# A change to a kernel

A Trainium2 kernel in Tile. Each change is traced through the code before it is run; then its result is given, and at the end why.

## The inputs

From the reference program:

~~~python
D_MODEL = 1024
BATCH = 1
SEQ = 256
DEPTH = 1
DEC_BATCH = 8
DEC_SEQ = 4
PAST_LEN = 2048
PAGE_SIZE = 128
N_META = 16
D_MIX = D_MODEL
NORM_EPS = 1e-6
GLA_WIDTH = D_MIX // 2
GLA_HEADS = 4
GLA_QK = GLA_WIDTH // 2
GLA_DK = GLA_QK // GLA_HEADS
GLA_DV = GLA_WIDTH // GLA_HEADS
GLA_GATE_RANK = 16
GLA_GATE_NORM = 16.0
GLA_CHUNK = 64
GLA_COLS = 2 * GLA_QK + 2 * GLA_WIDTH + GLA_GATE_RANK
RWKV_WIDTH = D_MIX - GLA_WIDTH
RWKV_HEAD = 64
RWKV_HEADS = RWKV_WIDTH // RWKV_HEAD
RWKV_DECAY_RANK = 64
RWKV_AAA_RANK = 64
RWKV_GATE_RANK = 128
RWKV_DECAY_SCALE = 0.606531
RWKV_GN_EPS = 64e-5
RWKV_COLS = 3 * RWKV_WIDTH + RWKV_DECAY_RANK + RWKV_AAA_RANK + RWKV_GATE_RANK
IN_COLS = GLA_COLS + RWKV_COLS
N_GROUPS = 4
EXPERTS_PER_GROUP = 8
N_EXPERTS = N_GROUPS * EXPERTS_PER_GROUP
TOP_K_INNER = 2
D_EXPERT = 512
kernel_name = 'hymba_gla_rwkv7_hmoe_step'
F32 = jnp.float32
~~~

The reference program's inputs, by name, type and shape:

~~~text
x_prompt: float32 [1, 256, 1024]
x_sample: float32 [8, 4, 1024]
state_gla: float32 [1, 8, 4, 64, 128]
state_rwkv: float32 [1, 8, 8, 64, 64]
state_shift: float32 [1, 8, 1792]
meta_tokens: float32 [16, 1024]
norm_mix: float32 [1, 1024]
w_in: float32 [1, 1024, 3344]
gla_gate_w2: float32 [1, 16, 256]
gla_gate_b: float32 [1, 256]
gla_norm: float32 [1, 128]
rwkv_mu: float32 [1, 1792]
rwkv_w0: float32 [1, 512]
rwkv_w2: float32 [1, 64, 512]
rwkv_a0: float32 [1, 512]
rwkv_a2: float32 [1, 64, 512]
rwkv_g2: float32 [1, 128, 512]
rwkv_kk: float32 [1, 512]
rwkv_ka: float32 [1, 512]
rwkv_rk: float32 [1, 8, 64]
rwkv_ln_w: float32 [1, 512]
rwkv_ln_b: float32 [1, 512]
w_out: float32 [1, 1024, 1024]
norm_ffn: float32 [1, 1024]
router_group_w: float32 [1, 1024, 4]
router_group_b: float32 [1, 4]
router_expert_w: float32 [1, 4, 1024, 8]
router_expert_b: float32 [1, 4, 8]
moe_w1: float32 [1, 32, 1024, 512]
moe_w3: float32 [1, 32, 1024, 512]
moe_w2: float32 [1, 32, 512, 1024]
norm_final: float32 [1024]
~~~

## The kernel

This version passes the check below. Parts that the changes do not touch are left out, as marked.

~~~python
from contextlib import ExitStack
import numpy as np
import concourse.bass as bass
import concourse.tile as tile
from concourse import mybir
from concourse.bass import ds
from concourse._compat import with_exitstack
F32 = mybir.dt.float32
F32R = mybir.dt.float32r
U8 = mybir.dt.uint8
BF16 = mybir.dt.bfloat16
AF = mybir.ActivationFunctionType
ALU = mybir.AluOpType
PSUM = bass.MemoryType.PSUM
P = 128
D = 1024
KT = D // P
NP = 272
NS = 8
LS = 4
T = NP + NS * LS
TP = 320
NCH = 5
NE = 32
FE = 512
CAP = 64
SET, MOST = 4, 4
DYN = NE - SET
UNITS = [range(e, e + 4) for e in (0, *range(SET + MOST, NE, 4))] + [range(e, e + 2) for e in range(SET, SET + MOST, 2)]
FOURS = len(UNITS) - MOST // 2
GROUPS = [range(0, 1), range(1, 3), range(3, 7), range(7, 9)]
PACE = {1: (3, 3, 2), 4: (1, 2, 1), 5: (1, 2, 1)}
GN = 16.0
DECAY = 0.606531
_PRM = {}
# ... lines 36 to 40 left out
NPRM = _off
_CST = {}
_off = 0
for _n, _w in (("ident", 128), ("bones", 128), ("sm", 128), ("smt", 128), ("seg", 9)):
    _CST[_n] = (_off, _off + _w)
    _off += _w
NCST = _off
NLEV = 6
LEVELS = (16, 8, 4, 2, 1, 0)
def _segments():
    return np.array([0] * 16 + [1 + i // LS for i in range(NS * LS)])
def _constants():
    c = np.zeros((P, NCST), np.float32)
    def put(name, a):
        lo, hi = _CST[name]
        c[: a.shape[0], lo:hi] = a
    put("ident", np.eye(P))
    blk = np.arange(P) // 64
    put("bones", (blk[:, None] == blk[None, :]).astype(np.float32))
# ... lines 60 to 65 left out
    same = (seg[:, None] == seg[None, :]) & (seg[:, None] >= 0)
    put("smt", (m & same[s, t]).astype(np.float32))
    sg = (seg[np.arange(P) % 64][:, None] == np.arange(9)[None, :]).astype(np.float32)
    put("seg", sg)
    lev = np.zeros((P, 2, NLEV, 32), np.float32)
    j = np.arange(32)[:, None]
    i = np.arange(32)[None, :]
    for n, mm in enumerate(LEVELS):
        if mm:
            ok = (j // (2 * mm) == i // (2 * mm)) & (j % (2 * mm) < mm) & (i % (2 * mm) >= mm)
        else:
            ok = j == i
        for q in range(4):
            lev[32 * q:32 * q + 32, 0, n] = ok
        for q in range(2):
            a, b = seg[32 * q + np.arange(32)][:, None], seg[32 * q + np.arange(32)][None, :]
            lev[32 * q:32 * q + 32, 1, n] = ok & (a == b) & (a >= 0)
    ns = {}
    starts = [NP + LS * b for b in range(NS)]
    for name, first in (("nsr", [0, 64, 128, 192, 256]), ("nsg", [0, 128, 256])):
        n = np.ones(T, np.float32)
        n[first + starts] = 0
        ns[name] = np.broadcast_to(n, (P, T))
    rt = np.zeros((P, 128 + CAP + 12), np.float32)
    rt[:, 0:128] = np.arange(P)[:, None] < np.arange(P)[None, :]
    rt[:, 128:128 + CAP] = np.arange(CAP) + 1
    rt[:, 128 + CAP:] = [4, 3, 2, 1, 8, 7, 6, 5, 4, 3, 2, 1]
    return dict(cst=c, lev=lev, rt=rt, **ns)
RANK = {'decay': 0.82, 'level': 0.67, 'square': 0.1, 'norm': -0.32, 'clear': 1.55, 'units': -0.06, 'lora': 1.59, 'g2': 0.38, 'key': -0.54, 'receptance': 0.65, 'value': -0.29, 'scores': 1.72, 'inverse': -0.29, 'values': -0.76, 'keys': 1.67, 'sample_sides': -0.35, 'merge': -0.74, 'chain': 2.51, 'gates': -0.63, 'qk': -0.82, 'levels': 1.7, 'gla_values': 1.7, 'gla_gates': 1.29, 'head_norms': -0.91, 'tail_norms': 0.44, 'rwkv_samples': 2.32, 'rwkv_state': 0.69, 'gla_states': 2.02, 'gla_out': 4.49, 'gla_tail': 1.89, 'gla_samples': 2.51, 'project': 2.03, 'osplit': 2.69, 'wsplit': 4.94, 'oproj': -1.24, 'oproj1': -0.3, 'tokens1': -0.27, 'tokens': -0.27, 'weights': 1.66, 'router': -0.37, 'gather': 1.6, 'pair': 0.42, 'wload': 0.73, 'logits': 5.01, 'squares': -0.91, 'end': 2.71, 'group': 1.46, 'room': 0.57, 'sum': -0.49, 'shares': 1.88, 'back': 6.34, 'final': 6.23}
class Flow:
    NEAR = dict(T=0.096, V=0.123, S=0.19, G=0.224, D=0.5)
    def __init__(self):
        self.clock = dict.fromkeys("TVSGD", 0.0)
        self.jobs, self.queues, self.current = [], {}, None
        self.done = {}
        self.filler, self.passed = None, 0
        self.writes, self.reads, self.before, self.rings, self.open = {}, {}, {}, {}, {}
        self.held, self.given, self.slots, self.columns = {}, set(), {}, {}
        self.lags = {}
        self.free, self.freed = {}, 0
    def start(self, job, lag=0.0):
        self.jobs.append(job)
        self.jobs.sort(key=lambda j: self.lags.get(j, lag))
        self.queues[job], self.held[job], self.lags[job] = [], set(), lag
    def mark(self, name):
        self.queues[self.current].append(name)
    def after(self, *names):
        while not all(n in self.done for n in names):
            yield
    def tile(self, pool, shape, dt, tag=None, name=None, bufs=1):
        t = pool.tile(shape, dt, tag=tag or name, name=name, bufs=bufs)
        ring = self.rings.setdefault((id(pool), tag or name), [])
        if len(ring) >= bufs:
            self.before[t.tensor.name] = ring[-bufs]
        ring.append(t.tensor.name)
        if self.current is not None:
            self.held[self.current].add(t.tensor.name)
            self.open[t.tensor.name] = 1
        return t
    def take(self, make, tag, count, least=1):
        slots = self.slots.setdefault(tag, [None] * count)
        while True:
            free = [i for i, name in enumerate(slots) if not self.open.get(name)]
            if len(free) >= least:
                break
            yield
        i = min(free, key=lambda i: self.last(slots[i]))
        t = make(f"{tag}{i}")
        slots[i] = t.tensor.name
        return t
    def last(self, name):
        return max([0.0] + [r[4] for table in (self.writes, self.reads) for r in table.get(name, ())])
    def get(self, group):
        free = self.free.setdefault(group, [])
        while not free:
            yield
        return free.pop(0)
    def put(self, group, *room):
        self.queues[self.current].append([group, room])
    def give(self, t):
        self.held[self.current].remove(t.tensor.name)
        self.given.add(t.tensor.name)
    def release(self, *tiles):
        for t in tiles:
            for holds in (self.held[self.current], self.given):
                if t.tensor.name in holds:
                    holds.remove(t.tensor.name)
                    self.open[t.tensor.name] -= 1
    @staticmethod
    def box(ap):
        step, n = ap.ap[0]
        p = ap.offset // step if step else 0
        f = ap.offset % step if step else ap.offset
        span = sum(s * (c - 1) for s, c in list(ap.ap)[1:])
        return p, p + n, f, f + span + 1
    def ready(self, table, ap, engine):
        p0, p1, f0, f1 = self.box(ap)
        t = 0.0
        for a0, a1, b0, b1, when, by in table.get(ap.tensor.name, ()):
            if a0 < p1 and p0 < a1 and b0 < f1 and f0 < b1 and not (by == engine == "T"):
                t = max(t, when)
        return t
    def earliest(self, item, lag=0.0):
        engine, _, _, outs, ins, _ = item
# ... lines 170 to 181 left out
    def add(self, item):
        for ap in item[3] + item[4]:
            self.open[ap.tensor.name] = self.open.get(ap.tensor.name, 0) + 1
        if self.current is None:
            self.issue(item, self.earliest(item) or 0.0)
        else:
            self.queues[self.current].append(item)
    def issue(self, item, t):
        engine, price, late, outs, ins, call = item
# ... lines 191 to 195 left out
        self.clock[engine] = t + price
        end = t + price + late
        for table, aps, when in ((self.writes, outs, end), (self.reads, ins, end - late)):
            for ap in aps:
                r = table.setdefault(ap.tensor.name, [])
# ... lines 201 to 205 left out
    def step(self):
        heads, known = [], len(self.done) + self.freed
        for job in list(self.jobs):
            q = self.queues[job]
            while True:
                while q and not isinstance(q[0], tuple):
                    if isinstance(q[0], str):
                        self.done[q.pop(0)] = True
                    else:
                        group, room = q.pop(0)
                        self.free.setdefault(group, []).extend(room)
                        self.freed += 1
                if q:
# ... lines 219 to 221 left out
                self.current = None
                if over and not q:
                    self.jobs.remove(job)
                    for name in self.held.pop(job):
# ... lines 226 to 234 left out
        if heads:
            first = min(heads)
            engine = self.queues[first[3]][0][0]
            best = min((h for h in heads if self.queues[h[3]][0][0] == engine and h[0] <= first[0] + self.NEAR[engine]),
                       key=lambda h: h[1:3])
        if best is None:
            assert len(self.done) + self.freed > known, "no job can go on"
# ... lines 242 to 250 left out
    def run_until(self, *names):
        while not all(n in self.done for n in names):
            self.step()
class Engine:
    LATE = dict(T=0.213, V=0.2, S=0.35, G=0.214, D=2.0)
    def __init__(self, flow, engine, key):
        self.flow, self.engine, self.key = flow, engine, key
    def price(self, name, out, args):
# ... lines 259 to 279 left out
        def call(*args, **kw):
            aps = [a for a in list(args) + list(kw.values()) if isinstance(a, bass.AP)]
            if not aps:
                return method(*args, **kw)
            out = aps[0]
            outs = [out] + ([kw["accum_out"]] if "accum_out" in kw else [])
            ins = [a for a in aps if not any(a is o for o in outs)]
            key = self.key
            self.flow.add((key, self.price(name, out, args), self.LATE[key], outs, ins,
                           lambda: method(*args, **kw)))
        return call
@with_exitstack
def tile_step(ctx: ExitStack, tc: tile.TileContext, io):
    nc = tc.nc
    flow = Flow()
    V, S, G, PE, SP = (Engine(flow, e, k) for e, k in (
        (nc.vector, "V"), (nc.scalar, "S"), (nc.gpsimd, "G"), (nc.tensor, "T"), (nc.sync, "D")))
    start, mark, after, run_until = flow.start, flow.mark, flow.after, flow.run_until
    ctx.enter_context(tc.manual_schedule())
    def pool(stack, name, side):
        return stack.enter_context(tc.tile_pool(name=name, bufs=1, side=side, reuse_waits="tile"))
    keep = pool(ctx, "keep", "left")
    ps = ctx.enter_context(tc.tile_pool(name="ps", bufs=1, space=PSUM))
# ... lines 303 to 306 left out
    gl = pool(st_gl, "gl", "right")
    def room(tag):
        return ar if tag in ("a0", "a1", "a2", "a4", "a5", "s2", "s5") else rw
    def t10(slot, name, shape):
        return flow.tile(room(f"a{slot}"), shape, F32, tag=f"a{slot}", name=name, bufs=1)
    def t5(slot, name, shape):
        return flow.tile(room(f"s{slot}"), shape, F32, tag=f"s{slot}", name=name, bufs=1)
    def t1(name, least=1):
        return flow.take(lambda tag: flow.tile(rw, [P, TP], F32, tag=tag, name=name), "t1", 11, least)
    def bank(name, least=1):
        return flow.take(lambda tag: flow.tile(ps, [P, 512], F32, tag=tag, name=name), "b", 8, least)
    S.preload_act_table_set("natural_log_exp_and_others")
    one = keep.tile([P, 1], F32, name="one")
    V.memset(one, 1.0)
    def sigmoid(out, in_, scale=-1.0, bias=0.0):
        S.activation(out, in_, AF.Exp, scale=scale, bias=bias)
        S.activation(out, out, AF.Ln, bias=one[0:out.shape[0]])
        S.activation(out, out, AF.Exp, scale=-1.0)
    prm = keep.tile([P, NPRM], F32, name="prm")
    cst = keep.tile([P, NCST], F32, name="cst")
    xT = t10(0, "xT", [P, KT, T])
    pieces = {}
    def load_win(n):
        pieces[n] = flow.tile(ip, [P, 1024], F32, tag="win", name=f"win{n}", bufs=3)
        SP.dma_start(pieces[n], io["win"][n])
# ... lines 332 to 338 left out
    shT = flow.tile(ip, [P, 14, NS], F32, name="shT")
# ... lines 340 to 344 left out
    nsr = flow.tile(ip, [P, T], F32, name="nsr")
    SP.dma_start(nsr, io["nsr"])
    nsg = flow.tile(gl, [P, T], F32, name="nsg")
    SP.dma_start(nsg, io["nsg"])
    g2w = flow.tile(gl, [P, 256], F32, name="g2w")
    SP.dma_start(g2w, io["g2w"])
    def pr(name, j):
        lo = _PRM[name][0]
        return prm[:, lo + j:lo + j + 1]
    def cs(name):
        lo, hi = _CST[name]
        return cst[:, lo:hi]
    ident, bones = cs("ident"), cs("bones")
    def parts(tiles, src, eng):
        hi, lo = tiles
        S.copy(hi, src)
        eng.tensor_tensor(lo, src, hi.bitcast(F32), ALU.subtract)
        return hi, lo
    units, res = {}, {}
    def job_units():
        ring = []
        for n in range(27):
# ... lines 367 to 371 left out
            for i in range(2):
                if n < 13 and n % 2:
                    if n > 1:
                        yield from after(f"p{n - 2}_{i}")
                    if i == 0:
                        tag = f"a{n // 2 % 2 ^ 1}"
                        units[n] = flow.tile(room(tag), [P, 2, 1024], F32R, tag=tag, name=f"u{n}", bufs=1)
                    u = [units[n][:, z, i * 512:(i + 1) * 512] for z in range(2)]
                else:
                    yield from after(*ring[-3:-2])
                    ring.append(f"p{n}_{i}")
                    u = [flow.tile(ip, [P, 512], F32R, tag=t, name=f"{t}{n}_{i}", bufs=3) for t in ("uh", "ul")]
# ... lines 384 to 415 left out
    def inv_sqrt(out, in_, scale, eps, tmp):
        V.tensor_scalar(tmp, in_, scale, eps, op0=ALU.mult, op1=ALU.add)
        S.activation(tmp, tmp, AF.Ln)
        S.activation(out, tmp, AF.Exp, scale=-0.5)
    ones = keep.tile([P, P], F32, name="ones")
    V.memset(ones, 1.0)
    xh = flow.tile(ip, [P, KT, T], F32R, name="xh")
    xl = flow.tile(ip, [P, KT, T], F32R, name="xl")
    squares, rstd = [], []
    def job_square(q):
# ... lines 426 to 429 left out
        sq = squares[q // 2][:, q % 2]
# ... lines 431 to 438 left out
        if q == 3:
            rstdB = flow.tile(ip, [P, T], F32, name="rstdB")
# ... lines 441 to 444 left out
    def job_norm(k):
        S.activation(xh[:, k, :], xT[:, k, :], AF.Copy, scale=pr("nmix", k))
        V.scalar_tensor_tensor(xl[:, k, :], xT[:, k, :], pr("nmix", k), xh[:, k, :].bitcast(F32), op0=ALU.mult, op1=ALU.subtract)
        mark(f"x{k}")
        yield
    hp_ = flow.tile(ip, [P, 26], F32, name="hprm")
# ... lines 451 to 456 left out
    shout = flow.tile(rw, [P, 14, 9], F32, name="shout")
    def shifted(j, out):
        yield from after(f"in{j}", "shT", "rstd")
        o = res[f"in{j}"]
        V.tensor_tensor(out, o[:, :T], rstd[1], ALU.mult)
        flow.release(o)
        b = yield from t1(f"prev{j}")
        G.memset(b[:, 0:1], 0.0)
        S.activation(b[:, 1:T], out[:, 0:T - 1], AF.Copy, scale=pr("mu", j))
        S.copy(shout[:, j, :], out[:, NP - 1:T:LS])
        G.tensor_copy(b[:, NP:T:LS], shT[:, j, :])
        V.scalar_tensor_tensor(out, out, hp_[:, 12 + j:13 + j], b[:, :T], op0=ALU.mult, op1=ALU.add)
        flow.release(b)
    bones64 = flow.tile(rw, [P, P], F32, name="bones64")
    AR = t10(2, "AR", [P, 4, 2, TP])
    BK = t10(3, "BK", [P, 4, NCH, 2, 64])
    WL = flow.tile(rw, [P, 4, NCH], F32, name="WL")
    WLs = flow.tile(rw, [P, 4, NS], F32, name="WLs")
    late = {}
    def chunks(a):
        return a.rearrange("p (c t) -> p c t", c=NCH)
    def job_lora():
# ... lines 479 to 482 left out
        wa = flow.tile(ip, [P, T], F32, name="wa")
# ... lines 484 to 502 left out
    def job_g2():
        yield from after("lora3", "in9")
        g2 = flow.tile(ip, [P, T], F32, tag="wa", name="g2")
        yield from shifted(9, g2)
        sigmoid(g2, g2)
        late["g2"] = g2
        mark("g2")
# ... lines 510 to 515 left out
        V.tensor_tensor_scan(cum, nsr, sw, 0.0, op0=ALU.mult, op1=ALU.add)
# ... lines 517 to 519 left out
        S.activation(exc, exc, AF.Exp, scale=-DECAY)
        S.activation(win, cum, AF.Exp, scale=-DECAY)
        S.activation(cum, cum, AF.Exp, scale=DECAY)
# ... lines 523 to 532 left out
        sq = sqf[:, :T]
        S.activation(sq, kx, AF.Square, scale=pr("kk", p))
# ... lines 535 to 540 left out
        S.activation(sq, sq, AF.Exp, scale=-0.5)
# ... lines 542 to 546 left out
        S.activation(ta, ta, AF.Identity, scale=pr("ka", p), bias=hp_[:, 8 + p:9 + p])
# ... lines 548 to 556 left out
    def job_receptance(p):
# ... lines 558 to 562 left out
        bl = flow.tile(rw, [P, P], F32, tag="bl", name=f"bl{p}", bufs=1)
# ... lines 564 to 573 left out
    def job_value(p):
        yield from after("lora0")
        vx = late["vT"][:, p, :T]
        yield from shifted(10 + p, vx)
        mark(f"val{p}")
        yield from after(f"bon{p}", "g2")
        o = yield from bank(f"ps_g{p}")
        PE.matmul(o[:, :T], lw[:, 1, p * P:(p + 1) * P], late["g2"], start=True, stop=True)
        yield
        G.tensor_tensor(late["bon"][:, p, :], late["bon"][:, p, :], vx, ALU.mult)
        S.copy(late["gate"][:, p, :], o[:, :T])
        mark(f"gate{p}")
    sm, smt = cs("sm"), cs("smt")
    def score(o, p, q, c):
        r = slice(64 * q, 64 * q + 64)
        rhs = AR[r, p, :, 64 * c:64 * c + 64]
        PE.matmul(o, BK[r, p, c, :, :].rearrange("p a t -> p (a t)"), rhs, start=True, stop=True)
# ... lines 591 to 625 left out
    def halves(q):
        return slice(64 * q, 64 * q + 64), slice(64 * (1 - q), 64 * (1 - q) + 64)
# ... lines 628 to 673 left out
    def job_inverse():
# ... lines 675 to 696 left out
        ZZ = late["ZZ"] = t5(2, "ZZ", [P, 20, 64])
# ... lines 698 to 707 left out
        late.update(T1=T1, Zd=Zd)
# ... lines 709 to 737 left out
    SPt = flow.tile(rw, [P, 4, 2, 64], F32, name="SPt")
# ... lines 739 to 757 left out
    def pairs(a):
        return a.rearrange("p (x i) -> p x i", x=4)
    def job_chain():
        yield from after("values", "keys", "inv0", "inverse")
        Sc, ZZ, UVa, BKa, GVa = (late[n] for n in ("Sc", "ZZ", "UV", "BKa", "GV"))
        YT = late["YT"] = t5(0, "YT", [P, 4, TP])
        state = None
        for c in range(NCH):
# ... lines 766 to 826 left out
            if c < 4:
                if state is not None:
                    flow.release(state)
                state = flow.tile(rw, [P, 4, 64], F32, tag="state", name=f"state{c}", bufs=2)
# ... lines 831 to 847 left out
        yc, sq = (yield from t1(f"yc{p}")), (yield from t1(f"ysq{p}"))
# ... lines 849 to 865 left out
        def four(t):
            return t[:, 0:4 * n].rearrange("p (x t) -> p x t", x=4)
        def wide(name):
            lo = _PRM[name][0]
            return prm[:, lo:lo + 4].unsqueeze(2).to_broadcast([P, 4, n])
        PE.matmul(four(o), bones64, YT[:, :, w], start=True, stop=True)
        yield
        yc, sq = (yield from t1("yct")), (yield from t1("ysqt"))
# ... lines 874 to 945 left out
    qT = flow.tile(gl, [P, 2, TP], F32, name="qT")
    kT = flow.tile(gl, [P, 2, TP], F32, name="kT")
    bT = flow.tile(gl, [P, 2, TP], F32, name="bT")
    Vt = flow.tile(ip, [P, 3, 512], F32, name="Vt")
    sg = flow.tile(gl, [P, 4, T], F32, name="sg")
    levt = flow.tile(gl, [P, 2, NLEV, 32], U8, name="levt")
    def g1(name):
        return flow.take(lambda tag: flow.tile(gl, [P, T], F32, tag=tag, name=name), "g1", 3)
# ... lines 954 to 972 left out
    def job_qk(j, out, by, name):
        yield from after(f"in{j}")
        V.scalar_tensor_tensor(out, res[f"in{j}"][:, :T], by, rstd[1], op0=ALU.mult, op1=ALU.mult)
        flow.release(res[f"in{j}"])
        mark(name)
# ... lines 978 to 992 left out
    def job_gla_gates():
        for h in range(4):
            yield from after(f"in{23 + h}")
            z = yield from g1(f"gg{h}")
            V.tensor_tensor(z, res[f"in{23 + h}"][:, :T], rstd[1], ALU.mult)
            flow.release(res[f"in{23 + h}"])
            sigmoid(sg[:, h, :], z)
            G.tensor_tensor(sg[:, h, :], z, sg[:, h, :], ALU.mult)
            flow.release(z)
            mark(f"gg{h}")
    AT = flow.tile(ip, [P, 2, 2, 2, P], F32, name="AT")
    ATt = flow.tile(gl, [P, 2, 2, 48], F32, name="ATt")
    acc = flow.tile(gl, [P, 2, 4, 32], F32, name="acc")
    accT = flow.tile(gl, [48, 2, 2, 32], F32, name="accT")
    def job_clear():
        yield from after("x7")
        for t in (qT, kT):
            G.memset(t[:, :, T:TP], 0.0)
        G.memset(Vt[:, 2, :], 0.0)
        for t in (AT, ATt, acc, accT):
            G.memset(t, 0.0)
        G.tensor_copy(levt, levf)
        mark("clear")
    ISC = 1.0 / GN
# ... lines 1017 to 1020 left out
        def hv(t):
            return t[:, 0:n].rearrange("p (n h m) -> p n h m", h=2, m=m)
# ... lines 1023 to 1089 left out
    ALL = (64, 32, 16, 8, 4, 2, 1, 0)
# ... lines 1091 to 1103 left out
    sgl = flow.tile(gl, [P, 2, NS, P], F32, name="sgl")
    ket = flow.tile(gl, [P, 3, 256], F32, name="ket")
    dl = flow.tile(gl, [P, 2, 11], F32, name="dl")
# ... lines 1107 to 1113 left out
        S.activation(dl, dl, AF.Exp, scale=ISC)
# ... lines 1115 to 1164 left out
    onesd = flow.tile(gl, [P, P], F32, name="onesd")
    V.memset(onesd, 1.0 / P)
    qs = flow.tile(gl, [P, 2, 2, 48], F32, name="qs")
    def gla_norm(o, sq, gates, heads, times, eng):
        S.activation(sq, o, AF.Square)
        yield
# ... lines 1171 to 1181 left out
    def job_gla_out(q):
# ... lines 1183 to 1192 left out
        sq = flow.tile(gl, [P, 512], F32, name="osq")
        yield from gla_norm(o, sq, sg[:, q:4:2, 0:256], slice(q, 4, 2), slice(0, 256), V)
        mark(f"gla{q}")
    def job_gla_tail():
        yield from after("AT", "gso")
        o = (yield from bank("ps_ot", 2))[:, 0:192]
        ov = o.rearrange("p (h t) -> p h t", h=4)
        for h in range(4):
            PE.matmul(ov[:, h, :], Vt[:, 2, h * P:(h + 1) * P], ATt[:, h % 2, h // 2, :], start=True, stop=True)
        so = late["gso"]
        V.tensor_tensor(so, so, o, ALU.add)
        yield from after(*[f"gg{h}" for h in range(4)])
        sq = (yield from t1("osqt"))[:, 0:192]
        yield from gla_norm(so, sq, sg[:, :, 256:T], slice(0, 4), slice(256, T), G)
        mark("glat")
# ... lines 1208 to 1289 left out
    flow.filler = job_project(range(1, 27))
    start(flow.filler, RANK["project"])
    run_until("projected1", *[f"{n}{p}" for n in ("gate", "val", "rec", "key") for p in range(4)])
    SPN = 3
    NA = 3
    rows = [P, P, T - 2 * P]
    wouts, oTs, spare = {}, [], []
    def xr(j):
        return late["xr"][:, j]
    def lasting(pool, shape, dt, tag, name, bufs=1):
        t = flow.tile(pool, shape, dt, tag=tag, name=name, bufs=bufs)
        flow.give(t)
        return t
    def whole(t):
        return t[:, 0:FE], t[:, FE:D], t
    def job_room_gl():
        yield from after("AT", "gst", "gso")
        for tag in ("qT", "kT", "bT"):
            spare.append(lasting(gl, [P, FE], F32, tag, f"room_{tag}"))
            flow.put("half", spare[-1])
# ... lines 1310 to 1323 left out
    def room_x(tag):
        t = lasting(ip, [P, KT, T], F32, tag, f"room_{tag}").rearrange("p a b -> p (a b)")
        flow.put("w", whole(t[:, 0:D]), whole(t[:, D:2 * D]))
    def job_room_scores():
        yield from after("glo0", "glo1")
        flow.put("half", *whole(lasting(ip, [P, D], F32, "AT", "room_AT"))[0:2])
    def job_room_values():
        yield from after("vm")
        t = lasting(ip, [P, D + FE], F32, "Vt", "room_Vt")
        flow.put("w", whole(t[:, 0:D]))
        flow.put("half", t[:, D:])
    def job_room_chunks():
        flat = [late[n].rearrange("p c q x i -> p (c q x i)") for n in ("UV", "BKa")] + \
            [t.rearrange("p c x i -> p (c x i)") for t in late["Sc"]]
        for i in range(2):
            yield from after(f"Y{2 * i + 1}")
            flow.put("w", *[whole(t[:, i * D:(i + 1) * D]) for t in flat])
        yield from after("chain")
        flow.put("half", *[t[:, 2 * D:] for t in flat[2:]])
        yield from after("uvs")
        flow.put("half", *[t[:, 2 * D:] for t in flat[:2]])
    def job_room_chain():
        yield from after("chain", "oT")
        t = lasting(ar, [P, 2 * D + FE], F32, "a2", "room_a2")
        flow.put("w", whole(t[:, 0:D]), whole(t[:, D:2 * D]))
        flow.put("half", t[:, 2 * D:])
        oTs.extend(lasting(ar, [P, 4, T], F32R, tag, f"oT{tag}") for tag in ("s2", "s5"))
        mark("oTs")
    def job_wload():
        for n in range(2 * KT):
            wouts[n] = yield from flow.get("half")
            SP.dma_start(wouts[n], io["wout"][n])
            mark(f"wload{n}")
    def job_osplit(k):
        yield from after("oTs", f"rwkv{k}", "rwkvt")
        parts((oTs[0][:, k], oTs[1][:, k]), late["oT"][:, k], V if k % 2 else G)
        mark(f"o{k}")
    def job_wsplit():
        for n in range(2 * KT):
            yield from after(f"wload{n}", *([f"pj{n - 3}"] if n >= 3 else ["projected1"]))
            u = [flow.tile(ip, [P, FE], F32R, tag=t, name=f"wout_{t}{n}", bufs=3) for t in ("uh", "ul")]
            units["o", n] = parts(u, wouts[n], V)
            mark(f"wo{n}")
            if n < 3 or not any(wouts[n] is t for t in spare):
                flow.put("half", wouts[n])
            else:
                mark(f"left{sum(wouts[i] is t for i in range(3, n + 1) for t in spare)}")
            flow.release(*u)
            yield
    def job_oproj(part):
        for n in range(part * KT, part * KT + KT):
            j = n % KT
            yield from after(f"wo{n}", *([] if n >= KT else ["gla0", "gla1", "glat"]))
            o = yield from bank(f"ps_op{n}")
            hi, lo = units["o", n]
            for k in range(4):
                if n >= KT:
                    yield from after(f"o{k}")
                x = [t[:, k] for t in (oTs if n >= KT else late["oG"])]
                for i, (w, a) in enumerate(((hi, 0), (hi, 1), (lo, 0))):
                    PE.matmul(o[:, :T], w[:, k * P:(k + 1) * P], x[a], start=(k + i == 0), stop=(k == 3 and i == 2))
            mark(f"pj{n}")
            yield from after("xr")
            V.tensor_tensor(xr(j), o[:, :T], xr(j), ALU.add)
            flow.release(o)
            if n >= KT:
                mark(f"hT{j}")
    weights = {}
    early = [(x, m, 3) for m in ("w1", "w3") for x in (0, 1)]
    def load_piece(t, m, x, i, number=None):
        src = io[m][x, i] if number is None else io[m][ds(number, 1), i].rearrange("o p f -> p (o f)")
        if len(t) == 3:
            SP.dma_start(t[2], src)
        else:
            for z in range(2):
                SP.dma_start(t[z], src[:, z * FE:(z + 1) * FE])
        mark(f"{m}_{x}_{i}")
    def job_weights():
# ... lines 1402 to 1406 left out
        for p, m in order:
            for i in range(4):
                for x in UNITS[p]:
                    if (x, m, i) in early:
                        continue
                    t = weights[m, x, i] = yield from flow.get("w")
                    if x >= SET and x not in numbers:
                        yield from after("numbers")
                        numbers[x] = nc.values_load(number[0:1, x - SET:x - SET + 1], engines=[mybir.EngineType.SP],
                                                    min_val=SET, max_val=NE - 1, skip_runtime_bounds_check_because=
                                                    "a sum with one term, out of the numbers of the experts")
                    load_piece(t, m, x, i, numbers.get(x))
    start(job_room_gl(), RANK["room"])
    start(job_room_in(), RANK["room"])
    start(job_room_chunks(), RANK["room"])
    start(job_room_chain(), RANK["room"])
    start(job_room_scores(), RANK["room"])
    start(job_room_values(), RANK["room"])
    start(job_wload(), RANK["wload"])
    start(job_weights(), RANK["weights"])
    for k in range(4):
        start(job_osplit(k), RANK["osplit"])
    start(job_wsplit(), RANK["wsplit"])
    for i in range(2):
        start(job_oproj(i), RANK[("oproj", "oproj1")[i]])
    run_until("rwkv_states", "gla_states", *[f"o{k}" for k in range(4)], "left3")
    st_rw.close()
    st_gl.close()
    moe = pool(ctx, "moe", "left")
    wk = pool(ctx, "wk", "right")
    hl = [[flow.tile(moe, [P, D], F32R, name=f"hl{i}{a}") for a in range(NA)] for i in range(2)]
    rtc = flow.tile(moe, [P, P + CAP + 12], F32, name="rtc")
    S.dma_start(rtc, io["rt"])
    tri, iota, first4, first8 = (rtc[:, a:b] for a, b in ((0, P), (P, P + CAP), (P + CAP, P + CAP + 4), (P + CAP + 4, P + CAP + 12)))
    comb = flow.tile(moe, [P, NA, NE], F32, name="comb")
    pos = flow.tile(moe, [P, NA, NE], F32, name="pos")
    resid = flow.tile(moe, [P, NA, NE], F32, name="resid")
    flag = flow.tile(moe, [P, 1], mybir.dt.int32, name="flag")
    pcomb = flow.tile(moe, [P, NA, NE], F32, name="pcomb")
    ppos = flow.tile(moe, [P, NA, NE], F32, name="ppos")
    number = flow.tile(moe, [P, DYN], mybir.dt.int32, name="number")
    rstd = flow.tile(moe, [P, NA, 1], F32, name="rstd")
    xgs, rooms = {}, {}
    shares = flow.tile(moe, [P, NA, len(UNITS), 5], F32, name="shares")
    def job_more_room():
        for m in GROUPS[0]:
            rooms["xg", m] = whole(lasting(wk, [P, D], F32, f"xg{m}", f"room_xg{m}"))
        for q, (pl, n) in enumerate(((moe, 4), (wk, 4))):
            for i in range(n):
                flow.put("w", whole(lasting(pl, [P, D], F32, f"w{i}", f"room_w{q}{i}")))
            flow.put("half", lasting(pl, [P, FE], F32, "half", f"room_half{q}"))
        yield from after(*[f"pj{n}" for n in range(2 * KT)])
        for i, tag in enumerate(("s2", "s5")):
            flow.release(oTs[i])
            flow.put("w", whole(lasting(ar, [P, D], F32, tag, f"room_o{i}")))
# ... lines 1462 to 1474 left out
        for t, (x, m, i) in zip(held, early):
            weights[m, x, i] = t
            load_piece(t, m, x, i)
        flow.put("w", hs[6:8], hs[8:10])
        yield from after("rstd2", *[f"hl{a}_1" for a in range(NA)])
        flow.release(late["xr"])
        room_x("xh")
        yield from after("w30")
        for i, (tag, t) in enumerate(ys):
            flow.release(t)
            flow.put("y", lasting(ip, [P, FE], F32R, tag, f"room_y{i}", 3))
        flow.put("s", *hs[2:6])
    start(job_more_room(), RANK["room"])
    rt = pool(st_rt, "rt", "left")
    rwn = flow.tile(rt, [P, KT, 36], F32, name="rwn")
    rbB = flow.tile(rt, [P, 36], F32, name="rbB")
    S.dma_start(rwn, io["rw"])
    S.dma_start(rbB, io["rb"].partition_broadcast(P))
    X = mybir.AxisListType.X
    trib, onesb = (flow.tile(rt, [P, P], BF16, name=n) for n in ("trib", "onesb"))
    V.tensor_copy(trib, tri)
    V.memset(onesb, 1.0)
    def r(name, w):
        return flow.tile(rt, [P, NA] + list(w), F32, name=name)
    def job_tokens(i, a):
        n, w = rows[a], slice(i * 512, (i + 1) * 512)
        yield from after(f"hT{4 * i}")
        o = yield from bank(f"ps_hp{i}{a}")
        for j in range(4):
            yield from after(f"hT{4 * i + j}")
            PE.transpose(o[:n, j * P:(j + 1) * P], xr(4 * i + j)[:, a * P:a * P + n], ident)
        yield
        S.copy(hl[0][a][:n, w], o[:n])
        if i:
            yield from after("oh0")
        V.tensor_tensor(hl[1][a][:n, w], o[:n], hl[0][a][:n, w].bitcast(F32), ALU.subtract)
        mark(f"hl{a}_{i}")
    def job_squares():
        sums = late["sums"] = flow.tile(rt, [P, T], F32, name="sums")
        flow.give(sums)
        for j in range(KT):
            yield from after(f"hT{j}")
            sq = sums if j == 0 else flow.tile(rt, [P, T], F32, tag="hsq", name=f"hsq{j}", bufs=2)
            S.activation(sq, xr(j), AF.Square)
            if j:
                V.tensor_tensor(sums, sums, sq, ALU.add)
                flow.release(sq)
            yield
        mark("sums")
    def job_logits():
        lo = _PRM["nffn"][0]
        V.tensor_tensor(rwn, rwn, prm[:, lo:lo + 8].unsqueeze(2).to_broadcast([P, KT, 36]), ALU.mult)
        ol = yield from bank("ps_rt")
        V.memset(ol[:, 0:NA * 36], 0.0)
        for j in range(KT):
            yield from after(f"hT{j}")
            for a in (0, 2, 1):
                PE.matmul(ol[:rows[a], a * 36:(a + 1) * 36], xr(j)[:, a * P:a * P + rows[a]], rwn[:, j, :],
                          start=(j + a == 0), stop=(j == KT - 1 and a == 1))
            yield
        late["ol"] = ol
        flow.give(ol)
        mark("raw")
    def job_rms():
        yield from after(f"hT{KT - 1}")
        os_ = yield from bank("ps_sq")
        V.memset(os_[:, 0:NA], 0.0)
        yield from after("sums")
        sums = late["sums"]
        for a, n in enumerate(rows):
            PE.matmul(os_[:n, a:a + 1], sums[:, a * P:a * P + n], ones[:, 0:1], start=True, stop=True)
        inv_sqrt(rstd[:, :, 0], os_[:, 0:NA], 1.0 / D, 1e-6, rstd[:, :, 0])
        mark("rstd2")
        yield from after("raw")
        ol = late["ol"]
        lg = r("lg", [36])
        V.tensor_tensor(lg, ol[:, 0:NA * 36].rearrange("p (a x) -> p a x", a=NA), rstd.to_broadcast([P, NA, 36]), ALU.mult)
        V.tensor_tensor(lg, lg, rbB.unsqueeze(1).to_broadcast([P, NA, 36]), ALU.add)
        flow.release(ol)
        late["lg"] = lg
        mark("logits")
    def top(out, vals, best, order):
        shape = list(out.shape)
        V.tensor_tensor(out, vals, best.to_broadcast(shape), ALU.is_equal)
        for _ in shape[2:]:
            order = order.unsqueeze(1)
        V.tensor_tensor(out, out, order.to_broadcast(shape), ALU.mult)
        m = r(f"m{out.tensor.name}", shape[2:-1] + [1])
        V.tensor_reduce(m, out, axis=X, op=ALU.max)
        V.tensor_tensor(out, out, m.to_broadcast(shape), ALU.is_equal)
    def by_group(a):
        return a.unsqueeze(3).to_broadcast([P, NA, 4, 8])
    def job_group():
        yield from after("logits")
        gmax, oh, gv = r("gmax", [1]), r("oh", [4]), late["lg"][:, :, 0:4]
        late.update(gmax=gmax, oh=oh)
        V.tensor_reduce(gmax, gv, axis=X, op=ALU.max)
        mark("gmax")
        top(oh, gv, gmax, first4)
        mark("group")
    def job_router():
        yield from after("logits")
        ev = late["lg"][:, :, 4:36].rearrange("p a (g e) -> p a g e", g=4)
        m1, m2 = r("m1", [4, 1]), r("m2", [4, 1])
        oh1, oh2, both = (r(n, [4, 8]) for n in ("oh1", "oh2", "both"))
        sel = flow.tile(rt, [P, NA, 4, 8], BF16, name="sel")
        late.update(m1=m1, m2=m2, oh1=oh1, oh2=oh2)
        V.tensor_reduce(m1, ev, axis=X, op=ALU.max)
# ... lines 1583 to 1586 left out
        yield
        V.scalar_tensor_tensor(both, oh1, -3e38, ev, op0=ALU.mult, op1=ALU.add)
        V.tensor_reduce(m2, both, axis=X, op=ALU.max)
        top(oh2, both, m2, first8)
        yield
        V.tensor_tensor(both, oh1, oh2, ALU.add)
        mark("tops")
        yield from after("group")
        oh = late["oh"]
        V.tensor_tensor(sel, both, by_group(oh), ALU.mult)
        mark("sel")
        selv = sel.rearrange("p a g e -> p a (g e)")
        for a in (0, 2, 1):
            n = rows[a]
            for b in range(a + 1):
                PE.matmul(o[:n, a * NE:(a + 1) * NE], (trib if b == a else onesb)[:rows[b], :n], selv[:rows[b], b],
                          start=(a == 0), stop=(a == b == 1))
        V.scalar_tensor_tensor(pos, o[:, 0:NA * NE].rearrange("p (a e) -> p a e", a=NA), 1.0, selv, op0=ALU.add, op1=ALU.mult)
        mark("pos")
        yield
        for a, n in enumerate(rows):
            PE.matmul(oc[:, 0:NE], onesb[:n], selv[:n, a], start=(a == 0), stop=(a == 2))
        mark("counts")
        yield from after("turns", "comb")
        cap, over, most = (flow.tile(rt, [P, n], F32, name=f"cap{n}") for n in (NE, NE + 1, 1))
# ... lines 1612 to 1621 left out
    def job_order():
        yield from after("counts")
        key, turn = (flow.tile(rt, [P, DYN], F32, name=n) for n in ("key", "turn"))
# ... lines 1625 to 1629 left out
        def by_row(a, n=half):
            return a.unsqueeze(2).to_broadcast([P, n, DYN])
        def by_col(a, n=half):
            return a.unsqueeze(1).to_broadcast([P, n, DYN])
        halves_ = slice(0, half), slice(half, DYN)
        V.scalar_tensor_tensor(key, late["oc"][:, SET:NE], 64.0, iota[:, 0:DYN], op0=ALU.mult, op1=ALU.subtract)
        for z in halves_:
            V.tensor_tensor(prod, by_col(key), by_row(key[:, z]), ALU.is_ge)
            V.tensor_reduce(turn[:, z], prod, axis=X, op=ALU.add)
        mark("turns")
        yield
        V.tensor_tensor(one_hot, by_col(turn, DYN), by_row(iota[:, 0:DYN], DYN), ALU.is_equal)
        for z in halves_:
            V.tensor_tensor(prod, one_hot[:, z], by_col(iota[:, 0:DYN]), ALU.mult)
            V.tensor_reduce(key[:, z], prod, axis=X, op=ALU.add)
        V.tensor_scalar_add(key, key, SET - 1.0)
        V.tensor_copy(number, key)
        mark("numbers")
        for src, dst, name in ((pos, ppos, "ppos"), (comb, pcomb, "pcomb")):
            if src is comb:
                yield from after("comb")
            for a in range(NA):
                for z in halves_:
                    V.tensor_tensor(prod, one_hot[:, z], by_col(src[:, a, SET:]), ALU.mult)
                    V.tensor_reduce(dst[:, a, SET:][:, z], prod, axis=X, op=ALU.add)
                yield
            mark(name)
        flow.put("s", ta, tb)
        G.tensor_copy(shares[:, :, 1:FOURS, 1:5], pcomb[:, :, SET + MOST:].rearrange("p a (m x) -> p a m x", x=4))
        G.tensor_copy(shares[:, :, FOURS:, 1:3], pcomb[:, :, SET:SET + MOST].rearrange("p a (m x) -> p a m x", x=2))
        mark("shares2")
        yield from after("over")
        mark("router")
    def job_shares():
        yield from after("gmax")
        gd, ptop, tmp = r("gd", [4]), r("ptop", [1]), r("tmp", [4, 8])
        G.tensor_tensor(gd, late["lg"][:, :, 0:4], late["gmax"].to_broadcast([P, NA, 4]), ALU.subtract)
        S.activation(gd, gd, AF.Exp)
        yield from after("tops", "group")
        oh, oh1, oh2 = (late[n] for n in ("oh", "oh1", "oh2"))
        e2, s2 = r("e2", [4]), r("s2", [4])
        G.tensor_tensor(e2, late["m2"][:, :, :, 0], late["m1"][:, :, :, 0], ALU.subtract)
        S.activation(e2, e2, AF.Exp)
        V.tensor_reduce(ptop, gd, axis=X, op=ALU.add)
# ... lines 1674 to 1682 left out
        mark("comb")
        G.tensor_copy(shares[:, :, 0, 1:5], comb[:, :, 0:SET])
        G.tensor_copy(shares[:, :, :, 0], rstd.to_broadcast([P, NA, len(UNITS)]))
        mark("shares")
    for i in range(2):
        for a in range(NA):
            start(job_tokens(i, a), RANK[("tokens", "tokens1")[i]] + 0.01 * a)
    start(job_logits(), RANK["logits"])
    start(job_squares(), RANK["squares"])
    start(job_rms(), RANK["squares"])
    start(job_group(), RANK["group"])
    start(job_router(), RANK["router"])
    start(job_shares(), RANK["shares"])
    start(job_order(), RANK["router"])
    PAIRS = len(UNITS)
    def slots_of(out, m, n=1):
        x, ne = UNITS[m], n * len(UNITS[m])
        c = P // len(x)
        src = (ppos if m else pos)[:, :, x[0]:x[0] + ne]
        V.tensor_tensor(out.rearrange("p a (e c) -> p a e c", c=c), src.unsqueeze(3).to_broadcast([P, NA, ne, c]),
                        iota[:, 0:c].unsqueeze(1).unsqueeze(1).to_broadcast([P, NA, ne, c]), ALU.is_equal)
    def job_slots(b):
        m0, nm = GROUPS[b][0], len(GROUPS[b])
        yield from after("ppos" if b else "pos", *([f"gat{b - 1}"] if b else []), *([f"y{m0 - 3 if b < 3 else m0 - 4}"] if b > 1 else []))
        oh = flow.tile(wk, [P, NA, nm * P], F32R, tag="oh", name=f"oh{b}", bufs=1)
# ... lines 1708 to 1733 left out
    def job_back(m):
        yield from after("shares", *([f"back{m - 1}"] if m else []), *(["shares2"] if m else []))
        oh = flow.tile(wk, [P, NA, P], F32, tag="ohp", name=f"ohp{m}", bufs=1)
        slots_of(oh, m)
        late[f"ohp{m}"] = oh
        ohT = flow.tile(wk, [P, T], F32R, tag="ohT", name=f"ohT{m}", bufs=3)
        sw = flow.tile(wk, [P, 3], F32, tag="sw", name=f"sw{m}", bufs=4)
# ... lines 1741 to 1761 left out
        V.scalar_tensor_tensor(act, h1, rs, act, op0=ALU.mult, op1=ALU.mult)
# ... lines 1763 to 1765 left out
        V.scalar_tensor_tensor(act, h3, rs, act, op0=ALU.mult, op1=ALU.mult)
# ... lines 1767 to 1771 left out
        hT = late[f"hT{m}"] = yield from flow.get("s")
# ... lines 1773 to 1788 left out
    def job_add(m):
        for a, n in enumerate(rows):
            yield from after(f"acc{a}", f"ps_sc{m}_{a}")
            for u in range(2):
                o, hv = late[f"ps_sc{m}_{u}{a}"], hp[a][u][:n]
                V.tensor_tensor(hv, hv, o[:n], ALU.add)
                flow.release(o)
                mark(f"sum{m}_{a}{u}")
                yield
    h13 = {}
    def experts():
        def given(name):
            t = yield from bank(name)
            flow.give(t)
            return t
# ... lines 1804 to 1845 left out
        def turned(m):
            yield from after(f"act{m}")
            o = late[f"ps_hT{m}"] = yield from given(f"ps_hT{m}")
            act = late[f"act{m}"]
            for j in range(4):
                PE.transpose(o[:, j * P:(j + 1) * P], act[:, j * P:(j + 1) * P], ident)
            mark(f"ps_hT{m}")
        def gather(count):
            for _ in range(count):
                if not pieces:
# ... lines 1856 to 1865 left out
                yield
        def back(m):
            if m >= PAIRS:
                return
            yield from after(f"ohp{m}")
            o = late[f"ps_ot{m}"] = yield from given(f"ps_ot{m}")
            oh = late[f"ohp{m}"]
            for a, n in enumerate(rows):
                PE.transpose(o[:, a * P:a * P + n], oh[:n, a], ident[:n, :n])
            for a, n in enumerate(rows):
                PE.matmul(o[:, T:T + 1 + len(UNITS[m])], oh[:n, a], shares[:n, a, m, 0:1 + len(UNITS[m])],
                          start=(a == 0), stop=(a == 2))
            mark(f"ps_ot{m}")
# ... lines 1879 to 1933 left out
    def job_sum(a):
        yield from after("h0")
        hp[a] = yield from flow.get("w")
        n = rows[a]
        for u in range(2):
            w = slice(u * FE, (u + 1) * FE)
            G.tensor_tensor(hp[a][u][:n], hl[0][a][:n, w].bitcast(F32), hl[1][a][:n, w].bitcast(F32), ALU.add)
        mark(f"acc{a}")
    def job_end(a, u):
        yield from after(f"sum{LAST - 1}_{a}{u}")
        n = rows[a]
        ends[a, u] = yield from bank(f"ps_end{a}{u}")
        flow.give(ends[a, u])
        PE.matmul(ends[a, u][:n], ident[:n, :n], hp[a][u][:n], start=True, stop=False)
        mark(f"end{a}{u}")
    def norm_out(src, outs, rs):
        def square(a, u):
            o, s = outs[a][u], rs[a][:rows[a], u:u + 1]
            yield from after(f"sum{LAST}_{a}{u}")
            if (a, u) == (1, 0):
                V.tensor_copy(o, src[a, u])
                V.scalar_tensor_tensor(o, o, 1.0, o, op0=ALU.mult, op1=ALU.mult, accum_out=s)
            else:
                S.activation(o, src[a, u], AF.Square, accum_out=s)
        def root(a):
            r_ = rs[a][:rows[a]]
            V.tensor_tensor(r_[:, 2:3], r_[:, 0:1], r_[:, 1:2], ALU.add)
            inv_sqrt(r_[:, 3:4], r_[:, 2:3], 1.0 / D, 1e-6, r_[:, 2:3])
        def out(a, u):
            n, o, w = rows[a], outs[a][u], slice(u * FE, (u + 1) * FE)
            if a == 2:
                S.activation(o, src[a, u], AF.Copy, scale=rs[a][:n, 3:4])
                V.tensor_tensor(o, o, late["nfB"][u][:n], ALU.mult)
            else:
                V.scalar_tensor_tensor(o, src[a, u], rs[a][:n, 3:4], late["nfB"][u][:n], op0=ALU.mult, op1=ALU.mult)
            SP.dma_start(io["o_y"][a * P:a * P + n, w], o)
# ... lines 1970 to 1995 left out
    def job_final():
        outs, rs = [], []
        for a, n in enumerate(rows):
            t = yield from flow.get("w")
            outs.append([t[u][:n] for u in range(2)])
            rs.append(flow.tile(wk, [P, 4], F32, name=f"frs{a}"))
        finals.extend((outs, rs))
        yield from after(*[f"end{a}{u}" for a in range(NA) for u in range(2)])
        yield from norm_out({k: o[:rows[k[0]]] for k, o in ends.items()}, outs, rs)
        mark("final")
# ... lines 2006 to 2086 left out
    tiles = _column_tiles()
# ... lines 2088 to 2091 left out
    def put(name, v, w=P):
        lo, hi = _PRM[name]
        prm[:, lo:hi] = v.reshape(-1, P).T
# ... lines 2095 to 2128 left out
_OUTS = {"o_y": (T, D), "o_glp": (P, 2, P), "o_rwp": (P, 4, 64), "o_sh": (P, 14, 9), "o_gls": (P, 2, NS, P),
         "o_rws": (P, 4, NS, 64)}
def kernel(**inputs):
# ... lines 2132 to 2136 left out
    io = {n: nc.dram_tensor(f"in_{n}", a.shape, mybir.dt.from_np(a.dtype), kind="ExternalInput").ap()
          for n, a in arrays.items()}
    for n, shape in _OUTS.items():
        io[n] = nc.dram_tensor(n, shape, F32, kind="ExternalOutput").ap()
# ... lines 2141 to 2157 left out
~~~

## The check

Each version is built for the chip and then run in the instruction-level simulator with its race detector on. The run must end, and the outputs must be finite and agree with the reference within bounds. A version can fail by a data race, a semaphore race, a deadlock, NaN or inf, wrong values, a read of memory that it has not written, or a refusal by the build. The simulator fills memory that was never written with NaN and refuses most reads of bytes that still belong to an earlier tile. Tile gives a tile its slot at its first write; tiles of one tag take their slots in the order in which the code first writes them, while other ready work may be reordered; a deadlock over slots is found when the kernel is built.

## Change 1, to the kernel above

~~~diff
--- before.py
+++ after.py
@@ -91,7 +91,7 @@
     rt[:, 128:128 + CAP] = np.arange(CAP) + 1
     rt[:, 128 + CAP:] = [4, 3, 2, 1, 8, 7, 6, 5, 4, 3, 2, 1]
     return dict(cst=c, lev=lev, rt=rt, **ns)
-RANK = {'decay': 0.82, 'level': 0.67, 'square': 0.1, 'norm': -0.32, 'clear': 1.55, 'units': -0.06, 'lora': 1.59, 'g2': 0.38, 'key': -0.54, 'receptance': 0.65, 'value': -0.29, 'scores': 1.72, 'inverse': -0.29, 'values': -0.76, 'keys': 1.67, 'sample_sides': -0.35, 'merge': -0.74, 'chain': 2.51, 'gates': -0.63, 'qk': -0.82, 'levels': 1.7, 'gla_values': 1.7, 'gla_gates': 1.29, 'head_norms': -0.91, 'tail_norms': 0.44, 'rwkv_samples': 2.32, 'rwkv_state': 0.69, 'gla_states': 2.02, 'gla_out': 4.49, 'gla_tail': 1.89, 'gla_samples': 2.51, 'project': 2.03, 'osplit': 2.69, 'wsplit': 4.94, 'oproj': -1.24, 'oproj1': -0.3, 'tokens1': -0.27, 'tokens': -0.27, 'weights': 1.66, 'router': -0.37, 'gather': 1.6, 'pair': 0.42, 'wload': 0.73, 'logits': 5.01, 'squares': -0.91, 'end': 2.71, 'group': 1.46, 'room': 0.57, 'sum': -0.49, 'shares': 1.88, 'back': 6.34, 'final': 6.23}
+RANK = {'decay': 0.82, 'level': 0.67, 'square': 0.1, 'norm': -0.32, 'clear': 1.55, 'units': -0.06, 'lora': 1.59, 'g2': 0.38, 'key': -0.54, 'receptance': 0.65, 'value': -0.29, 'scores': 1.72, 'inverse': -0.29, 'values': -0.76, 'keys': 1.67, 'sample_sides': -0.35, 'merge': -0.74, 'chain': 2.51, 'gates': -0.63, 'qk': -0.82, 'levels': 1.7, 'gla_values': 1.7, 'gla_gates': 1.29, 'head_norms': -0.91, 'tail_norms': 0.44, 'rwkv_samples': 2.32, 'rwkv_state': 0.69, 'gla_states': 2.02, 'gla_out': 4.49, 'gla_tail': 1.89, 'gla_samples': 2.51, 'project': 2.03, 'osplit': 2.69, 'wsplit': 4.94, 'oproj': -1.24, 'oproj1': -0.3, 'tokens1': -0.27, 'tokens': -0.27, 'weights': 1.66, 'router': -0.37, 'gather': 1.6, 'pair': 0.42, 'wload': 0.73, 'logits': -0.4, 'squares': -0.91, 'end': 2.71, 'group': 1.46, 'room': 0.57, 'sum': -0.49, 'shares': 1.88, 'back': 6.34, 'final': 6.23}
 class Flow:
     NEAR = dict(T=0.096, V=0.123, S=0.19, G=0.224, D=0.5)
     def __init__(self):
@@ -1524,14 +1524,24 @@
     def job_logits():
         lo = _PRM["nffn"][0]
         V.tensor_tensor(rwn, rwn, prm[:, lo:lo + 8].unsqueeze(2).to_broadcast([P, KT, 36]), ALU.mult)
-        ol = yield from bank("ps_rt")
+        by_col = yield from bank("ps_rt")
+        for j in range(0, KT, 2):
+            yield from after(f"hT{j}", f"hT{j + 1}")
+            for q in range(2):
+                PE.matmul(by_col[64 * q:64 * q + 36, :T], rwn[:, j + q, :], xr(j + q), start=(j == 0), stop=(j == KT - 2))
+            yield
+        ol = yield from bank("ps_lg")
         V.memset(ol[:, 0:NA * 36], 0.0)
-        for j in range(KT):
-            yield from after(f"hT{j}")
-            for a in (0, 2, 1):
-                PE.matmul(ol[:rows[a], a * 36:(a + 1) * 36], xr(j)[:, a * P:a * P + rows[a]], rwn[:, j, :],
-                          start=(j + a == 0), stop=(j == KT - 1 and a == 1))
-            yield
+        lt = flow.tile(rt, [P, T], F32, tag="hsq", name="lt", bufs=2)
+        for q in range(2):
+            z = slice(64 * q, 64 * q + 36)
+            (S.copy, V.tensor_copy)[q](lt[z], by_col[z, :T])
+        flow.release(by_col)
+        for a in range(NA):
+            for q in range(2):
+                z = slice(64 * q, 64 * q + 36)
+                PE.matmul(ol[:rows[a], a * 36:(a + 1) * 36], lt[z, a * P:a * P + rows[a]], ident[z, z],
+                          start=(q == 0), stop=(q == 1))
         late["ol"] = ol
         flow.give(ol)
         mark("raw")
~~~

### Trace

1. The diff, in its order.
   - `RANK['logits']` goes from 5.01 to -0.4. Only issue priority changes.
   - The `ps_rt` bank is renamed `by_col`. It receives eight matmuls, at partitions 0..35 and 64..99, columns 0..303.
   - A second bank, `ps_lg`, becomes `ol`, with the same memset over 108 columns.
   - A new tile `lt` [128, 304] F32 appears in pool `rt`, tag `hsq`, bufs 2.
   - Two copies, one by S and one by V, move `by_col` to `lt`, and `by_col` is then released.
   - Six matmuls of `lt[z, ...]` against `ident[z, z]` go into `ol`, three token blocks times q = 0, 1.

2. Does the rank let a matmul run before its input? Each trip keeps `yield from after(f"hT{j}", f"hT{j + 1}")`. The marks sit behind the adds into `xr(j)`, and Tile orders the actual write and read. `rwn` is multiplied before use, on a tracked tile. A rank moves no operand, so this closes.

3. Shapes of the first loop. Here `rwn[:, j + q, :]` is [128, 36] and `xr(j + q)` is [128, 304], so the output is [36, 304], or 1216 bytes of a 2048-byte bank. Trip j=0 handles tiles 0 and 1, j=4 handles 4 and 5, j=6 handles 6 and 7. All eight K-tiles are covered, even ones at partitions 0..35 and odd ones at 64..99.

4. Both q=0 and q=1 set `start` at j=0 in one bank. Does the second clear the first's bits? The Trainium skill's PSUM page gives the zero region as the bank times the 32-partition quadrants written. Group q=0 covers quadrants 0 and 1; group q=1 covers quadrants 2 and 3. They are disjoint, so the partial sums survive. Each matmul has K=128, so the pair differs in column tile only, starting at 0 and 64. Different column tiles may access one bank at the same time.

5. Copies out of `by_col`. S reads partitions 0..35 and V reads 64..99. The quadrants differ, and Tile serializes two engines on one bank anyway. Both writes go to SBUF in F32, starting at partitions 0 and 64, 36 partitions each. `flow.release(by_col)` drops the hold, while the queued copies keep `open` above zero through `add`. The bank cannot be reassigned early.

6. Does `lt` in tag `hsq` tangle with `job_squares`? Suppose the ring is hsq4, hsq5, lt, hsq6, hsq7. Then `before[lt]` is hsq4, `before[hsq6]` is hsq5 and `before[hsq7]` is lt. `lt` is held until `job_logits` ends, and nothing between its creation and that end waits on `sums`. Its own work needs only its slot, `by_col`, a bank and the identity. If hsq6 is written before lt, hsq5 is already closed. The adds into `sums` run in order, so hsq4 is closed too, and both slots are sound. No cycle. The size equals that of `hsq`, so the pool does not grow.

7. Banks. `job_logits` now holds `by_col` while asking for `ps_lg`. `job_rms` can hold `ps_sq` while waiting for `raw`. That is three of eight. Each token job holds one bank and needs only `hT` marks and `oh0`; those of i=1 wait for `oh0` with a bank held, three more at most. This makes six, so `ps_lg` can still be met. Whether `experts` holds banks at that point is in left-out lines, but its printed helpers `turned` and `back` wait for `act` and `ohp`, which come after routing. No cycle is visible.

8. Bytes read by the last six matmuls. For q=0, `lt[0:36, ...]` was written by S; for q=1, `lt[64:100, ...]` was written by V. Rows 36..63 and 100..127 are never read. Token slices are 0:128, 128:256 and 256:304, all within the 304 written columns. `ident[0:36, 0:36]` and `ident[64:100, 64:100]` are diagonal blocks, both identities of size 36. The products are token-major logits, and q=0 plus q=1 gives the full sum over eight K-tiles. The values are right if the writes land.

9. Flags in `ol`. For a=0, q=0 starts and q=1 adds; then a=1 starts and clears bits, but a=0 has finished. For a=2 there are 48 rows; partitions 48..127 of columns 72..107 keep the memset zero for `job_rms`. The accumulation flags close.

10. What does the array do with a q pair? The operands' start partitions are 0 and 64, each with K=36, which needs two 32-row strips. The stationary and moving data of q=0 sit in rows 0..63 of the array, those of q=1 in rows 64..127. These are different row tiles. For a=0 both write `ol[:128, 0:36]`, the same bank, the same four quadrants, the same bytes.

11. Is anything ordering them? The pair is back to back in this job, with no `yield` or other instruction between. The TensorE page of the Trainium skill says matmuls on different row groups run concurrently, starting about 4 ns apart. Their completion in program order does not stop the overlap. Tile gives two TensorE instructions queue order only, and its notes except different row tiles into one bank from the safe cases. `Flow.ready` also skips the wait when `by == engine == "T"`.

12. Does a small width excuse it? The PSUM page reports `PSUM_COLLISION` for two TensorE writes from different row tiles in one bank and quadrant at four or more fp32 columns. Here 36 columns are written. The next boundary, a=0 q=1 then a=1 q=0, is again row tile 64 then row tile 0 in the same bank; a=2 repeats it on quadrants 0 and 1. The removed loop used K=128 for every write to `ol`, so all its writes shared one full-height tile. The hazard is new.

13. Weighing. Slots, banks, flags, shapes and the algebra hold on the printed lines. The conflict of steps 10 to 12 is met whenever the q pair issues adjacently, which is the likely schedule. It would show first as a PSUM bank conflict, before any comparison of outputs. The remaining doubt is whether the detector models row tiles of TensorE. The forecast is a failure by unordered access to one PSUM bank.

Verdict before the run: it fails with a data race (chance of passing: 20 in 100).

### Result

The version failed with a data race.

~~~text
PsumBankConflict: PSUM bank conflict (core 0): PE WRITE(ps_lg_3414) and the earlier PE WRITE(ps_lg_3414) both use PSUM bank 1, partitions 0-31, and nothing orders them: the earlier instruction is PE instruction #1747 and engine PE is only synchronized with PE instructions through #1742. PSUM collision: two Tensor Engine matmuls from different row tiles (stationary operands at SBUF partitions 0 and 64, tiling mode 64x128) write the same PSUM bank quadrant (partitions 0-127 and 0-127) without ordering. The PE array runs different row tiles of one tiling mode concurrently; on trn2 this is NRT error 1004 (PSUM_COLLISION) at 4 or more fp32 columns per matmul and silently wrong sums at 1-2 columns.
Prior Instruction I-3427 :  PE Matmult wait:S[Activation_49]>=345 out=[dt.float32@ps_lg_3414_set:[[512, 128], [1, 36]]] in=[dt.float32@cst_79_set:[[521, 36], [1, 36]], dt.float32@lt_3415_set:[[304, 36], [1, 128]]] start_tensor_calc=True stop_tensor_calc=False tile_size=(64, 128) tile_position=(0, 0) 
Current Instruction I-3432 :  PE Matmult wait:S[DVE_49]>=396 out=[dt.float32@ps_lg_3414_set:[[512, 128], [1, 36]]] in=[dt.float32@cst_79_set+33408:[[521, 36], [1, 36]], dt.float32@lt_3415_set+19456:[[304, 36], [1, 128]]] start_tensor_calc=False stop_tensor_calc=True tile_size=(64, 128) tile_position=(64, 0) 
~~~

## Trying a fix

Steps 10 to 12 found it: I-3427 (`tile_position=(0, 0)`) and I-3432 (`tile_position=(64, 0)`) are the a=0 pair, q=0 and q=1, on `ps_lg_3414`. Both must contract over all 128 partitions, with the unwritten rows of `lt` made finite.

~~~diff
--- before.py
+++ after.py
@@ -1534,4 +1534,5 @@
         V.memset(ol[:, 0:NA * 36], 0.0)
         lt = flow.tile(rt, [P, T], F32, tag="hsq", name="lt", bufs=2)
+        V.memset(lt, 0.0)
         for q in range(2):
             z = slice(64 * q, 64 * q + 36)
@@ -1541,5 +1542,5 @@
             for q in range(2):
                 z = slice(64 * q, 64 * q + 36)
-                PE.matmul(ol[:rows[a], a * 36:(a + 1) * 36], lt[z, a * P:a * P + rows[a]], ident[z, z],
+                PE.matmul(ol[:rows[a], a * 36:(a + 1) * 36], lt[:, a * P:a * P + rows[a]], ident[:, z],
                           start=(q == 0), stop=(q == 1))
         late["ol"] = ol
~~~

All six writes into `ol` now use K=128, one full-height row tile, so queue order suffices. `ident[:, z]` selects rows 0..35 or 64..99 of `lt`; the other rows meet zero weights and are written by the memset. The sum and the flags are unchanged. The memset is now the first write of `lt`, which shifts the order in tag `hsq` slightly, and the new rank may hide a slot deadlock; both seem small risks. Chance of passing: 86 in 100.

The patched version passed the check.

The pass confirms that six K=128 writes into `ol`, with `lt` zeroed first, end the conflict and keep the values; the patched version was not run on a chip. It cures the fault: it gives up the overlap of the two row tiles, which was the fault itself, and it adds one memset. The "zero weights" of the try are the zeros of `ident[:, z]`, which is the moving operand; `lt` is the stationary one. "Both must contract over all 128 partitions" is too strong: a PSUM bank of its own for each q, summed afterwards, would also separate them. The memset was not tested alone.

## Why change 1 failed

The PSUM page of the Trainium skill decides it: TensorE writes from different row tiles of one tiling mode into one bank and quadrant collide unless something orders them, and queue order does not. Before the change every matmul into `ol` had K=128, so no second row tile existed. A chip would be harmed: the page reports error 1004 measured at four or more fp32 columns, and here there are 36.

The trace in hindsight. The forecast of the trace was right, and by the right cause; steps 10 to 12 decided it. Step 7 rested on the left-out `experts` lines and step 6 on an assumed ring order; the patched version passed with the same banks, tag and rank, so neither brought a fault in this schedule. The result settles step 13's doubt: the detector does model TensorE row tiles. It names only the a=0 pair; the later boundary of step 12, a=0 q=1 then a=1 q=0, is likely the same conflict, and the failing run did not reach it.

To carry over. When a full-height matmul is split into partial-K matmuls whose operands start at different partitions, check whether they write one PSUM bank quadrant with nothing but queue order between them. Accumulating into the same output does not order different row tiles.
